# A change to a kernel

A Trainium2 kernel in raw Bass. Each change is traced through the code before it is run; then its result is given, and at the end why.

## The inputs

From the reference program:

~~~python
D_MODEL = 1024
BATCH = 1
SEQ = 256
DEPTH = 1
PLE_DIM = 256
HEAD_DIM = 64
FOX_HEADS = 8
RWKV_HEADS = 8
FOX_WIDTH = FOX_HEADS * HEAD_DIM
RWKV_WIDTH = RWKV_HEADS * HEAD_DIM
MIX_WIDTH = FOX_WIDTH + RWKV_WIDTH
Q_BLOCK = 128
DECAY_LORA = 64
ICLR_LORA = 64
GATE_LORA = 128
FOX_IN = 4 * FOX_WIDTH + FOX_HEADS
RWKV_IN = 3 * RWKV_WIDTH + DECAY_LORA + ICLR_LORA + GATE_LORA
IN_WIDTH = FOX_IN + RWKV_IN
FOX_SPLIT_IDX = (FOX_WIDTH, 2 * FOX_WIDTH, 3 * FOX_WIDTH, 4 * FOX_WIDTH)
RWKV_SPLIT_IDX = (RWKV_WIDTH, 2 * RWKV_WIDTH, 3 * RWKV_WIDTH,
                  3 * RWKV_WIDTH + DECAY_LORA, 3 * RWKV_WIDTH + DECAY_LORA + ICLR_LORA)
N_EXPERTS = 32
TOP_K = 4
EXPERT_FF = 1024
SWIGLU_LIMIT = 7.0
SWIGLU_ALPHA = 1.702
MOE_BLOCK = 256
NORM_EPS = 1e-6
GN_EPS = 64e-5
kernel_name = "fox_rwkv7_hybrid_moe_ple_block"
~~~

The reference program's inputs, by name, type and shape:

~~~text
x: float32 [1, 256, 1024]
p: float32 [1, 1, 256, 256]
mix_norm: float32 [1, 1024]
w_in: float32 [1, 1024, 3848]
fox_f_bias: float32 [1, 8]
fox_q_norm: float32 [1, 64]
fox_k_norm: float32 [1, 64]
rwkv_mu: float32 [1, 1792]
rwkv_w0: float32 [1, 512]
rwkv_w2: float32 [1, 64, 512]
rwkv_a0: float32 [1, 512]
rwkv_a2: float32 [1, 64, 512]
rwkv_g2: float32 [1, 128, 512]
rwkv_k_k: float32 [1, 512]
rwkv_k_a: float32 [1, 512]
rwkv_r_k: float32 [1, 8, 64]
rwkv_ln_w: float32 [1, 512]
rwkv_ln_b: float32 [1, 512]
w_out: float32 [1, 1024, 1024]
moe_norm: float32 [1, 1024]
w_router: float32 [1, 1024, 32]
b_router: float32 [1, 32]
w_gu: float32 [1, 32, 1024, 2048]
b_gu: float32 [1, 32, 2048]
w_down: float32 [1, 32, 1024, 1024]
b_down: float32 [1, 32, 1024]
ple_norm: float32 [1, 1024]
w_ple_gate: float32 [1, 1024, 1024]
w_ple_proj: float32 [1, 256, 1024]
final_norm: float32 [1024]
~~~

## The kernel

This version passes the check below. Parts that the changes do not touch are left out, as marked.

~~~python
from contextlib import ExitStack
# ... lines 2 to 7 stand in the diff
AX = mybir.AxisListType
P = 128
D = 1024
SEQ = 256
TB = SEQ // P
KD = D // P
PLE = 256
HD = 64
NHEAD = 8
NJ = NHEAD * HD // P
CH = 64
NC = SEQ // CH
NE = 32
TOPK = 4
FF = 1024
KF = FF // P
LIMIT = 7.0
SALPHA = 1.702
EPS = 1e-6
GN_EPS = 64e-5
DECAY = 0.6065306597126334
SLOTS = 64
NCH = SEQ // SLOTS
# ... lines 31 to 36 stand in the diff
ZP = [(RW0 + 3 * FOXW, 256), (RW0 + FOXW, PW), (RW0, PW), (RW0 + 2 * FOXW, PW),
      (0, PW), (FOXW, PW), (3 * FOXW, PW), (2 * FOXW, PW)]
NPRE = len(ZP) + 2
Z_PIECE = [0] * 2 + [1] * 4 + [2] * 4 + [3] * 4 + [4] * 4 + [5] * 4 + [6] * 4
NZ = len(Z_PIECE)
N_SHIFT = 14
Z_DONE = [2, 6, 10, 14, 18, 22, 26, NZ + 3]
def layout(spec):
    at, out = 0, {}
    for name, n in spec:
        out[name] = (at, at + n)
        at += n
    return out, at
# ... lines 50 to 56 stand in the diff
LEVELS = range(1, 6)
PE_STEPS = ([f"hT{k}" for k in range(KD)] + ["z0", "z1"] + [f"z{n}" for n in range(2, 6)] + ["uwua"]
            + [f"z{n}" for n in range(6, 10)] + ["g", "ssk"] + [f"z{n}" for n in range(10, 18)] + ["bn"]
            + [f"z{n}" for n in range(18, NZ + 3)]
            + ["vp", "bp", "kp", "qss", "ma", "kss", "mk", "aa"])
def head_steps(h):
    return [f"sc{h}", f"pt{h}", f"o{h}"]
MIX_ORDER = []
for _i, _k in enumerate(LEVELS):
    MIX_ORDER += [("level", _k), ("head", _i)]
for _c in range(NC):
    MIX_ORDER += [("chunk", _c)] + ([("head", 5 + _c)] if 5 + _c < NHEAD else [])
# ... lines 69 to 77 left out
def fox_rwkv7_moe_ple(nc, t, out):
    with ExitStack() as ctx:
        def sb(name, shape, dt=F32):
            return ctx.enter_context(nc.sbuf_tensor(name, shape, dt))
        def sem(name):
            return ctx.enter_context(nc.semaphore(name))
        PS = ctx.enter_context(nc.psum_tensor("PS", [P, 8, 512], F32))
        PSF = PS[:, :, :].rearrange("p b n -> p (b n)")
        ring = sb("ring", [P, NSLOT, KD * PW])
        con = sb("con", [P, NCONST])
        prm = sb("prm", [P, NPARAM])
        xq = sb("xq", [P, TB * D])
        hT = sb("hT", [P, KD, SEQ])
        B = sb("B", [P, 15, D])
        FG = sb("FG", [P, NJ, SEQ])
        FV = sb("FV", [P, TB, FOXW])
        rz = sb("rz", [P, 4, SEQ + 4])
        LZ = sb("LZ", [P, 2, SEQ])
        lora = sb("lora", [P, 2 * FOXW])
        wff = sb("wff", [P, KD, NHEAD])
        wr = sb("wr", [P, KD, NE])
        brt = sb("brt", [P, NE])
        S = sb("S", [P, 2, NJ * HD])
        XU = sb("XU", [P, 2, NJ * HD])
        WC = sb("WC", [P, NJ * NC])
        col = sb("col", [P, 32])
        epsc = sb("epsc", [P, 4])
# ... lines 105 to 112 stand in the diff
            a = PARAM[name][0] + i
            return prm[:, a:a + 1]
        def b4(i):
            return B[:, i, :].rearrange("p (j t) -> p j t", j=NJ)
        def b16(i):
            return B[:, i, :].rearrange("p (g c) -> p g c", g=NJ * NC)
        def bank(b, w=512):
            return PS[:, b, 0:w]
        def banks16(b):
            return PSF[:, b * 512:b * 512 + 1024].rearrange("p (g c) -> p g c", g=16)
        def two(b):
            return PSF[:, b * 512:b * 512 + 1024]
        xs = xq[:, :].rearrange("p (b d) -> p b d", b=TB)
        QT = xq[:, 0:D].rearrange("p (j t) -> p j t", j=NJ)
        KT = xq[:, D:2 * D].rearrange("p (j t) -> p j t", j=NJ)
        hn = B[:, 0:2, :]
        AR = B[:, 10:12, :].rearrange("p a n -> p (a n)").rearrange("p (g s c) -> p g s c", g=16, s=2)
        rzf = rz[:, :, :].rearrange("p a b -> p (a b)")[:, 0:1024]
        att = rz[:, :, :].rearrange("p a b -> p (a b)")[:, 0:768].rearrange("p (s n) -> p s n", s=2)
# ... lines 132 to 154 stand in the diff
        s_vt = sem("gated_projection_done")
        s_x2 = sem("x_again_landed")
        s_gm = sem("moe_gain_landed")
        s_bt = sem("expert_bias_landed")
        s_tail = sem("tail_weights_landed")
        s_pe = sem("tensor_steps_done")
        s_dve = sem("vector_steps_done")
# ... lines 162 to 179 stand in the diff
        s_tact = sem("tail_scalar_steps_done")
        s_out = sem("output_stored")
        def value(names):
            return {n: i + 1 for i, n in enumerate(names)}
        pe_at = value(PE_STEPS)
# ... lines 185 to 195 left out
        DVE_STEPS = (["init", "rstd", "hn"] + [f"hT{k}" for k in range(0, KD, 2)]
# ... lines 197 to 199 left out
                     + ["rs2", "h2"] + [f"h2T{k}" for k in range(0, KD, 2)]
                     + ["lg", "sel", "gr", "rr", "rrT", "valid", "oh", "tabs"])
        ACT_STEPS = (["ssq", "sd"] + [f"hT{k}" for k in range(1, KD, 2)]
# ... lines 203 to 209 stand in the diff
        TACT_STEPS = ["ssq", "sd"] + [f"t{k}" for k in range(1, KD, 2)] + ["gate0", "gate1", "ssq2", "sd2"]
        tpe_at, tdve_at, tact_at = value(TPE_STEPS), value(TDVE_STEPS), value(TACT_STEPS)
        tables = {"dve": (DVE_STEPS, s_dve), "act": (ACT_STEPS, s_act), "pe": (PE_STEPS, s_pe),
                  "tdve": (TDVE_STEPS, s_tdve), "tact": (TACT_STEPS, s_tact), "tpe": (TPE_STEPS, s_tpe)}
        done = dict.fromkeys(tables, 0)
        def finish(ins, who, name):
            names, s = tables[who]
            assert names[done[who]] == name, (who, names[done[who]], name)
            done[who] += 1
            ins.then_inc(s, 1)
        block = ctx.enter_context(nc.Block())
        @block.sync
        def _(sp):
            sp.dma_start(xq[:, :], t["x"]).then_inc(s_in, 16)
            sp.dma_start(con[:, :], t["con"]).then_inc(s_in, 16)
            sp.dma_start(prm[:, :], t["prm"]).then_inc(s_in, 16)
            def piece(n, src, cols):
                sp.dma_start(ring[:, n % NSLOT, 0:KD * cols], src).then_inc(s_slot[n % NSLOT], 16)
            for n in range(NSLOT):
                piece(n, t[f"wz{n}"], ZP[n][1])
                if n == 0:
                    sp.dma_start(lora[:, :], t["lora"]).then_inc(s_aux, 16)
# ... lines 232 to 271 stand in the diff
            sp.wait_ge(s_out, 16 * TB)
        @block.tensor
        def _(pe):
            def fin(mm, name):
                finish(mm, "pe", name)
            ident = c_("ident")
            blk = c_("blk")
            pe.wait_ge(s_in, 48)
            pe.wait_ge(s_dve, dve_at["hn"])
            for k in range(KD):
                if k >= 4:
                    if k % 2:
                        pe.wait_ge(s_act, act_at[f"hT{k - 4}"])
                    else:
                        pe.wait_ge(s_dve, dve_at[f"hT{k - 4}"])
# ... lines 287 to 290 left out
            pe.wait_ge(s_dve, dve_at[f"hT{KD - 2}"])
            def z(n):
                if n >= 4:
                    pe.wait_ge(s_act, act_at[f"z{n - 4}"])
                piece = Z_PIECE[n] if n < NZ else 7
                first = n >= NZ or n == 0 or Z_PIECE[n - 1] != piece
                if first and n != NZ:
                    pe.wait_ge(s_slot[piece % NSLOT], 16 * (piece // NSLOT + 1))
# ... lines 299 to 322 left out
            for j in range(NJ):
                cols = slice((j % 2) * SEQ, (j % 2 + 1) * SEQ)
# ... lines 325 to 335 left out
            pe.wait_ge(s_dve, dve_at["ksq"])
# ... lines 337 to 339 left out
            pe.wait_ge(s_dve, dve_at["bprod"])
# ... lines 341 to 344 left out
            def per_head(b0, lhs, rhs, n=CH):
                for g in range(16):
                    for h2 in range(2):
                        rows = slice(64 * h2, 64 * h2 + 64)
# ... lines 349 to 355 left out
            pe.wait_ge(s_dve, dve_at["tildes"])
# ... lines 357 to 361 left out
            pe.wait_ge(s_dve, dve_at["qsq"])
            pe.wait_ge(s_act, act_at[f"z{NZ + 2}"])
# ... lines 364 to 368 left out
            pe.wait_ge(s_dve, dve_at["ksqf"])
            sums(2, rzf.rearrange("p (j t) -> p j t", j=NJ), "kss")
            pe.wait_ge(s_dve, dve_at["at"])
            fin(per_head(4, blocks(1), ar, 2 * CH), "mk")
            pe.wait_ge(s_dve, dve_at["mk"])
            fin(per_head(4, lambda rows, g: AR[rows, g, 0, :], blocks(4)), "aa")
            def level(k):
                pe.wait_ge(s_dve, dve_at[f"mq{k}"])
# ... lines 377 to 381 left out
            def head(h):
                j, rows = h // 2, slice(64 * (h % 2), 64 * (h % 2) + 64)
                dec = slice(rows.start, rows.start + 40)
                pe.wait_ge(s_dve, dve_at[f"ck{h}"])
# ... lines 386 to 391 left out
                pe.wait_ge(s_dve, dve_at[f"pr{h}"])
# ... lines 393 to 396 left out
                if h % 2 == 0 and h >= 2:
                    pe.wait_ge(s_dve, dve_at[f"o{h - 1}"])
# ... lines 399 to 403 left out
            def chunk(c):
                def both(b0, pairs):
                    for j in range(NJ):
                        g = j * NC + c
                        for h2 in range(2):
                            rows = slice(64 * h2, 64 * h2 + 64)
# ... lines 410 to 419 left out
                if c == 0:
                    pe.wait_ge(s_dve, dve_at["tt5"])
                else:
                    pe.wait_ge(s_dve, dve_at[f"s{c - 1}"])
                    pe.wait_ge(s_act, act_at[f"y{c - 1}"])
                fin(both(4, [(ar_(0), of(S, c % 2)), (blk_(2), blk_(3))]), f"x{c}")
                pe.wait_ge(s_act, act_at[f"x{c}"])
                fin(both(5, [(blk_(14), of(XU, 0))]), f"u{c}")
                pe.wait_ge(s_dve, dve_at[f"u{c}"])
                fin(both(7, [(blk_(6), of(XU, 1)), (blk_(7), blk_(3))]), f"d{c}")
                fin(both(6, [(of(S, c % 2), ar_(1)), (of(XU, 1), blk_(12)), (blk_(3), blk_(13))]), f"y{c}")
            for kind, n in MIX_ORDER:
                {"level": level, "head": head, "chunk": chunk}[kind](n)
            pe.wait_ge(s_act, act_at[f"y{NC - 1}"])
            sums(4, b4(8), "mean")
            pe.wait_ge(s_dve, dve_at["vsq"])
# ... lines 436 to 442 stand in the diff
                    for k in range(KD):
                        mm = pe.matmul(bank(2 * q + b), mixT[:, k, b * P:(b + 1) * P], w[:, k, :],
                                       start=(k == 0), stop=(k == KD - 1))
                    fin(mm, f"xo{2 * q + b}")
            pe.wait_ge(s_dve, dve_at["h2"])
            for k in range(KD):
                if k >= 4:
                    if k % 2:
                        pe.wait_ge(s_act, act_at[f"h2T{k - 4}"])
                    else:
                        pe.wait_ge(s_dve, dve_at[f"h2T{k - 4}"])
                for b in range(TB):
                    mm = pe.transpose(PS[:, 4 + k % 4, b * P:(b + 1) * P], H2[:, b, k * P:(k + 1) * P], ident)
                fin(mm, f"h2T{k}")
            pe.wait_ge(s_act, act_at[f"h2T{KD - 1}"])
            pe.wait_ge(s_dve, dve_at[f"h2T{KD - 2}"])
# ... lines 459 to 463 left out
            pe.wait_ge(s_dve, dve_at["sel"])
# ... lines 465 to 469 left out
            pe.wait_ge(s_dve, dve_at["rr"])
# ... lines 471 to 476 left out
            for b in range(TB):
                mm = pe.matmul(PS[:, 4, 0:1], B[:, 2 + b, 0:P], c_("ones")[:, 0:1], start=(b == 0), stop=(b == 1))
            fin(mm, "count")
            pe.wait_ge(s_dve, dve_at["valid"])
            fin(pe.matmul(PS[:, 5, 0:1], c_("tri"), col[:, 20:21], start=True, stop=True), "pos")
            pe.wait_ge(s_dve, dve_at["oh"])
            pe.wait_ge(s_act, act_at["grT"])
            OH = B[:, 4, 0:IW]
            for b in range(TB):
                mm = pe.matmul(PS[:, 6, b * 64:b * 64 + IW], B[:, 5, b * P:(b + 1) * P], OH, start=True, stop=True)
            fin(mm, "ri")
            for b in range(TB):
                mm = pe.matmul(PS[:, 7, b * 64:b * 64 + IW], B[:, 6, b * P:(b + 1) * P], OH, start=True, stop=True)
            fin(mm, "gi")
# ... lines 491 to 542 stand in the diff
                    for k in range(2):
                        mm = pe.matmul(bank(4 + 2 * b + q), pTt[:, k, b * P:(b + 1) * P],
                                       wproj[:, k, q * 512:(q + 1) * 512], start=(k == 0), stop=(k == 1))
            finish(mm, "tpe", "pp")
            pe.wait_ge(s_tdve, tdve_at["hn"])
            for k in range(KD):
                if k >= 4:
                    if k % 2:
                        pe.wait_ge(s_tact, tact_at[f"t{k - 4}"])
# ... lines 552 to 558 stand in the diff
            for b in range(TB):
                for q in range(2):
                    w = wgate[:, q, :].rearrange("p (k c) -> p k c", k=KD)
                    for k in range(KD):
                        mm = pe.matmul(bank(2 * b + q), hT[:, k, b * P:(b + 1) * P], w[:, k, :],
                                       start=(k == 0), stop=(k == KD - 1))
                finish(mm, "tpe", f"gate{b}")
        @block.scalar
        def _(act):
            chain = [0]
            def link(ins):
                chain[0] += 1
                ins.then_inc(s_al, 1)
                act.wait_ge(s_al, chain[0])
            def fin(ins, name):
                finish(ins, "act", name)
            def pe_done(name):
                act.wait_ge(s_pe, pe_at[name])
            eps = epsc[:, 0:1]
            act.wait_ge(s_in, 48)
            act.wait_ge(s_dve, dve_at["init"])
# ... lines 580 to 588 left out
            def z(n):
                pe_done(f"z{n}")
                if n < N_SHIFT:
                    if n >= 4:
                        act.wait_ge(s_dve, dve_at[f"sh{n - 4}"])
# ... lines 594 to 600 left out
                elif n == NZ:
                    fin(act.activation(tmp8[:, 0, :], PS[0:NHEAD, n % 4, 0:SEQ], ACT.Identity,
                                       bias=p_("fb")[0:NHEAD, :]), f"z{n}")
# ... lines 604 to 607 left out
            act.wait_ge(s_dve, dve_at["sh1"])
# ... lines 609 to 611 left out
            for j in range(NJ):
                cols = slice((j % 2) * SEQ, (j % 2 + 1) * SEQ)
# ... lines 614 to 620 left out
            act.wait_ge(s_dve, dve_at["scan"])
# ... lines 622 to 628 left out
            act.wait_ge(s_dve, dve_at["ffabs"])
# ... lines 630 to 642 left out
            def head(h):
                act.wait_ge(s_dve, dve_at[f"mx{h}"])
# ... lines 645 to 652 left out
            def chunk(c):
# ... lines 654 to 656 left out
                fin(act.activation(b4(8)[:, :, c * CH:(c + 1) * CH], PS[:, 6, 0:256].rearrange("p (j t) -> p j t", j=NJ),
                                   ACT.Copy), f"y{c}")
# ... lines 659 to 661 left out
            fin(act.activation(B[:, 1, :], two(6), ACT.Sqrt, bias=epsc[:, 1:2], scale=1.0 / HD), "gsd")
            act.wait_ge(s_dve, dve_at["xo3"])
            for b in range(TB):
                ins = act.activation(B[:, b, :], xs[:, b, :], ACT.Square, accum_out=col[:, b:b + 1])
            fin(ins, "ssq2")
            act.wait_ge(s_act, act_at["ssq2"])
            fin(act.activation(col[:, 2:4], col[:, 0:2], ACT.Sqrt, bias=eps, scale=1.0 / D), "sd2")
# ... lines 669 to 697 stand in the diff
                finish(ins, "tact", name)
                act.wait_ge(s_tact, tact_at[name])
            act.wait_ge(s_tdve, tdve_at["x3"])
            squares("ssq")
            finish(act.activation(col[:, 2:4], col[:, 0:2], ACT.Sqrt, bias=eps, scale=1.0 / D), "tact", "sd")
            for k in range(1, KD, 2):
                act.wait_ge(s_tpe, tpe_at[f"t{k}"])
# ... lines 705 to 711 stand in the diff
        @block.vector
        def _(v):
            chain = [0]
            def link(ins):
                chain[0] += 1
                ins.then_inc(s_vl, 1)
                v.wait_ge(s_vl, chain[0])
            def fin(ins, name):
                finish(ins, "dve", name)
                v.wait_ge(s_dve, dve_at[name])
            def pe_done(name):
                v.wait_ge(s_pe, pe_at[name])
            def act_done(name):
                v.wait_ge(s_act, act_at[name])
            def tt(o, a, b, op):
                return v.tensor_tensor(o, a, b, op)
# ... lines 728 to 870 left out
            link(tt(B[:, 8, :], B[:, 8, :], B[:, 1, :], ALU.mult))
            for j in range(NJ):
                ins = v.tensor_scalar(b4(8)[:, j, :], b4(8)[:, j, :], p_("ln_w", j), p_("ln_b", j), ALU.mult, ALU.add)
            link(ins)
            link(tt(B[:, 8, :], B[:, 8, :], B[:, 0, :], ALU.add))
            v.memset(S[:, :, :], 0.0)
            fin(tt(mixT[:, NJ:2 * NJ, :], b4(8), b4(5), ALU.mult), "mix")
            v.wait_ge(s_x2, 16)
            for g in range(4):
                pe_done(f"xo{g}")
                q, b = g // 2, g % 2
                dst = xs[:, b, q * 512:(q + 1) * 512]
# ... lines 883 to 889 stand in the diff
            fin(ins, "h2")
# ... lines 891 to 896 stand in the diff
            link(tt(LG, PS[:, 0, 0:2 * NE].rearrange("p (b e) -> p b e", b=TB),
                    brt[:, :].unsqueeze(1).to_broadcast([P, TB, NE]), ALU.add))
            top = B[:, 7, 0:16].rearrange("p (b n) -> p b n", b=TB)
            for b in range(TB):
                ins = v.max(top[:, b, :], R[:, b, :])
            link(ins)
            fin(v.tensor_scalar(col[:, 10:12].unsqueeze(2), top[:, :, 0:1], -1.0, None, ALU.mult), "lg")
            gt, eq, cum = (B[:, 8, a * 64:a * 64 + 64].rearrange("p (b e) -> p b e", b=TB) for a in range(3))
            for b in range(TB):
                v.tensor_scalar(gt[:, b, :], R[:, b, :], top[:, b, 3:4], None, ALU.is_gt)
                ins = v.tensor_scalar(eq[:, b, :], R[:, b, :], top[:, b, 3:4], None, ALU.is_equal)
            link(ins)
# ... lines 909 to 933 left out
            link(v.scalar_tensor_tensor(out=RT, in0=PS[:, 1, 0:2 * NE].rearrange("p (b e) -> p b e", b=TB), scalar=FAR,
                                        in1=SEL, op0=ALU.add, op1=ALU.mult))
            for b in range(TB):
                ins = tt(R[:, 4 + 4 * b:8 + 4 * b, :], RT[:, b, :].unsqueeze(1).to_broadcast([P, NCH, NE]),
                         c_("far").rearrange("p (c e) -> p c e", c=NCH), ALU.add)
            fin(ins, "rr")
            pe_done("rrT")
            fin(v.tensor_copy(B[:, 5, 0:SEQ], PS[:, 2, 0:SEQ]), "rrT")
            pe_done("count")
            fin(v.tensor_scalar(col[:, 20:21], PS[:, 4, 0:1], c_("thr"), None, ALU.is_gt), "valid")
# ... lines 944 to 961 stand in the diff
            W = v.value_load(EI[0:1, NITEM + 1:NITEM + 2], min_val=NE, max_val=NITEM)
            with v.Fori(0, W) as i:
                e = v.value_load(EI[0:1, bass.ds(i, 1)], min_val=0, max_val=NE - 1)
                n = [0]
                def link_i(ins):
# ... lines 967 to 1002 stand in the diff
                ins = tt(dst, bank(g), dst, ALU.add)
            fin_t(ins, "x3")
# ... lines 1005 to 1021 stand in the diff
            for b in range(TB):
                fin_t(v.scalar_tensor_tensor(out=xs[:, b, :], in0=xs[:, b, :], scalar=col[:, 4 + b:5 + b], in1=gfin,
                                             op0=ALU.mult, op1=ALU.mult), f"out{b}")
def constants(np):
    con = np.zeros((P, NCONST), np.float32)
    def put(name, a):
        con[:, CONST[name][0]:CONST[name][1]] = a
    p, f = np.arange(P)[:, None], np.arange(P)[None, :]
    s, t = (p % CH), np.arange(CH)[None, :]
    put("ident", p == f)
    put("blk", p // HD == f // HD)
    put("inclT", s <= t)
    put("strictT", s < t)
    for k in range(6):
        put(f"m{k}T", ((s ^ t) >> k == 1) & (t > s))
    put("m0", ((s ^ t) == 1) & (s > t))
    put("eye", s == t)
    causal = np.where(f <= p, 0.0, -1e30)
    put("causal", np.concatenate([causal, np.zeros((P, P)), causal], 1))
# ... lines 1041 to 1047 stand in the diff
    c = p // NE
    put("thr", np.where(c == 0, -1, SLOTS * c))
    put("eval", p % NE)
    put("far", -(FAR + SLOTS * (f // NE)))
    return con
def kernel(**inputs):
    import numpy as np
    import concourse.bacc as bacc
    from concourse.bass_utils import run_bass_kernel_spmd as run
    a = {k: np.asarray(v) for k, v in inputs.items()}
# ... lines 1058 to 1060 left out
    def cols(w):
# ... lines 1062 to 1074 left out
    prm[0:NHEAD, PARAM["fb"][0]] = a["fox_f_bias"][0]
    w_in = a["w_in"][0]
    host = {"x": chunks(a["x"][0]), "con": constants(np), "prm": prm,
            "lora": np.concatenate([np.concatenate([a["rwkv_w2"][0], a["rwkv_a2"][0]], 0), a["rwkv_g2"][0]], 1),
            "wff": chunks(w_in[:, 4 * FOXW:4 * FOXW + NHEAD]), "wr": chunks(a["w_router"][0]),
            "brt": rep(a["b_router"]), "gmoe": rep(a["moe_norm"]), "gfin": rep(a["final_norm"]),
            "pT": chunks(a["p"][0, 0].T), "wproj": chunks(a["w_ple_proj"][0]),
            "wo": np.stack([chunks(a["w_out"][0][:, q * PW:(q + 1) * PW]) for q in range(2)]),
            "wgate": np.stack([chunks(a["w_ple_gate"][0][:, q * PW:(q + 1) * PW]) for q in range(2)])}
    for n, (c0, w) in enumerate(ZP):
        host[f"wz{n}"] = chunks(w_in[:, c0:c0 + w])
# ... lines 1086 to 1093 stand in the diff
        w = np.ascontiguousarray(w)
        arrays[f"in_{name}"] = w
        t[name] = nc.dram_tensor(f"in_{name}", w.shape, mybir.dt.from_np(w.dtype), kind="ExternalInput").ap()
    out = nc.dram_tensor("out_0", (SEQ, D), F32, kind="ExternalOutput").ap()
    fox_rwkv7_moe_ple(nc, t, out.rearrange("(b p) d -> p b d", p=P))
    r = run(nc, [arrays], core_ids=[0])
    return r.results[0]["out_0"].reshape(1, SEQ, D)
~~~

## The check

Each version is built for the chip and then run in the instruction-level simulator with its race detector on. The run must end, and the outputs must be finite and agree with the reference within bounds. A version can fail by a data race, a semaphore race, a deadlock, NaN or inf, wrong values, a read of memory that it has not written, or a refusal by the build. The simulator fills memory that was never written with NaN and refuses most reads of bytes that still belong to an earlier tile.

## Change 1, to the kernel above

~~~diff
--- before.py
+++ after.py
@@ -2,6 +2,7 @@
 import concourse.bass as bass
 from concourse import mybir
 F32 = mybir.dt.float32
+F16 = mybir.dt.float16
 I32 = mybir.dt.int32
 ALU = mybir.AluOpType
 ACT = mybir.ActivationFunctionType
@@ -31,6 +32,9 @@
 NITEM = NE + SEQ * TOPK // SLOTS
 IW = NITEM + 1
 NSLOT = 6
+NRAW = 3
+WSCALE = 64.0
+MARKS = 3
 PW = 512
 FAR = 1000.0
 FOXW, RW0 = NHEAD * HD, 4 * NHEAD * HD + NHEAD
@@ -50,7 +54,7 @@
 CONST, NCONST = layout([("ident", P), ("blk", P), ("inclT", CH), ("strictT", CH), ("m0", CH)]
                        + [(f"m{k}T", CH) for k in range(6)]
                        + [("eye", CH), ("causal", 3 * P), ("reset", SEQ), ("tri", P), ("ones", SEQ),
-                          ("iota_s", SLOTS), ("delta", NHEAD), ("iota_i", IW), ("thr", 1), ("eval", 1),
+                          ("iota_s", 2 * SLOTS), ("delta", NHEAD), ("iota_i", IW), ("thr", 1), ("eval", 1),
                           ("far", P)])
 PARAM, NPARAM = layout([("mix", KD), ("ple", KD), ("mu", N_SHIFT), ("w0", NJ), ("a0", NJ), ("k_k", NJ),
                         ("k_a", NJ), ("r_k", NJ), ("ln_w", NJ), ("ln_b", NJ), ("qn", 1), ("kn", 1), ("fb", 1)])
@@ -105,8 +109,8 @@
         EI = sb("EI", [1, 64], I32)
         RI = sb("RI", [P, IW, TB])
         GI = sb("GI", [P, IW, TB])
-        bcur = sb("bcur", [P, 24])
-        bT = FG[:, :, :].rearrange("p a b -> p (a b)")[:, 0:NE * 24].rearrange("p (e n) -> p e n", n=24)
+        bcur = sb("bcur", [P, 16])
+        bT = FG[:, :, :].rearrange("p a b -> p (a b)")[:, 0:NE * 16].rearrange("p (e n) -> p e n", n=16)
         def c_(name):
             return con[:, CONST[name][0]:CONST[name][1]]
         def p_(name, i=0):
@@ -132,23 +136,30 @@
         lzf = LZ[:, :, :].rearrange("p a b -> p (a b)")[:, 0:384]
         mixT = hT
         H2 = B[:, 10:12, :]
+        H3 = B[:, 12:14, :]
         h2T = B[:, 0:2, :].rearrange("p a n -> p (a n)").rearrange("p (k t) -> p k t", k=KD)
-        gmoe = B[:, 12, :]
+        gmoe = B[:, 14, :]
         wgate = B[:, 0:8, :].rearrange("p (q a) n -> p q (a n)", q=2)
         wproj = B[:, 8:10, :]
-        pTt = B[:, 13, 0:512].rearrange("p (k t) -> p k t", k=2)
-        gfin = B[:, 14, :]
+        pTt = B[:, 14, 0:512].rearrange("p (k t) -> p k t", k=2)
+        gfin = B[:, 10, :]
+        bdn = ring[0:NE, NRAW, 0:D]
         ht2 = hT[:, :, :].rearrange("p a b -> p (a b)")
         e_g, e_s, e_l, e_act = (ht2[:, 512 * a:512 * a + 512] for a in range(4))
         fv2 = FV[:, :, :].rearrange("p a b -> p (a b)")
-        xg = fv2[:, 0:512].rearrange("p (k t) -> p k t", k=KD)
-        e_y = rzf[:, 0:512]
-        PM, PG = (fv2[:, a:a + TB * SLOTS].rearrange("p (b t) -> p b t", b=TB) for a in (512, 768))
-        GTs = rzf[0:SLOTS, 512:1024].rearrange("p (s t) -> p s t", s=2)
+        def half(ap):
+            return ap.bitcast(F16)
+        HH = half(B[:, 12, :]).rearrange("p (b d) -> p b d", b=TB)
+        HL = half(B[:, 13, :]).rearrange("p (b d) -> p b d", b=TB)
+        xh, xl, ah, al = (half(fv2[:, a:a + 256]) for a in (0, 256, 512, 768))
+        PM = half(rzf[:, 0:TB * SLOTS // 2]).rearrange("p (b t) -> p b t", b=TB)
+        PG = rzf[:, 128:128 + 2 * TB * SLOTS].rearrange("p (b t) -> p b t", b=TB)
+        GTs = rzf[:, 512:768]
+        ysb = B[:, 11, 0:512]
+        zpad = B[:, 11, 512:1024]
         CQ, CK, CKh = lora[:, 0:SEQ], lora[:, SEQ:2 * SEQ], lora[:, 2 * SEQ:3 * SEQ]
         tmp8 = B[0:8, 13, 0:768].rearrange("p (s t) -> p s t", s=3)
         R = B[:, 9, 0:24 * NE].rearrange("p (s e) -> p s e", e=NE)
-        ysb = B[0:SLOTS, 12, :]
         s_in = sem("inputs_landed")
         s_aux = sem("small_weights_landed")
         s_slot = [sem(f"slot{i}_landed") for i in range(NSLOT)]
@@ -162,18 +173,19 @@
         s_act = sem("scalar_steps_done")
         s_vl = sem("vector_op_done")
         s_al = sem("scalar_op_done")
+        s_hi = sem("high_parts_split")
+        s_lo = sem("low_parts_split")
         s_used = sem("expert_pieces_used")
+        s_sel = sem("selection_built")
         s_gath = sem("tokens_gathered")
-        s_xg = sem("gathered_tokens_in_sbuf")
+        s_xh = sem("gathered_high_parts")
+        s_xl = sem("gathered_low_parts")
+        s_gtp = sem("gate_matrix_transposed")
         s_gt = sem("gate_matrix_in_sbuf")
-        s_sel = sem("selection_built")
         s_glu = sem("glu_clamped")
         s_sig = sem("glu_sigmoid_done")
         s_eact = sem("expert_activation_done")
-        s_ps6 = sem("glu_bank_free")
-        s_yb = sem("expert_output_biased")
-        s_yt = sem("expert_output_transposed")
-        s_ys = sem("expert_output_in_sbuf")
+        s_ysb = sem("expert_output_in_sbuf")
         s_scat = sem("expert_output_added")
         s_tpe = sem("tail_tensor_steps_done")
         s_tdve = sem("tail_vector_steps_done")
@@ -203,7 +215,7 @@
                      + [f"z{n}" for n in range(6)] + ["lz", "swaa"] + [f"z{n}" for n in range(6, 10)] + ["nk", "exps", "g"]
                      + [f"z{n}" for n in range(10, NZ + 3)]
                      + ["ffe", "ffl", "vp", "bp", "kp", "qrs", "krs"] + mixa
-                     + ["gsd", "ssq2", "sd2"] + [f"h2T{k}" for k in range(1, KD, 2)] + ["lex", "grT"])
+                     + ["gsd", "ssq2", "sd2"] + [f"h2T{k}" for k in range(1, KD, 2)] + ["hh", "lex", "grT"])
         dve_at, act_at = value(DVE_STEPS), value(ACT_STEPS)
         TPE_STEPS = ["pp"] + [f"t{k}" for k in range(KD)] + ["gate0", "gate1"]
         TDVE_STEPS = ["x3", "rstd", "hn"] + [f"t{k}" for k in range(0, KD, 2)] + ["x40", "x41", "rstd2", "out0", "out1"]
@@ -232,40 +244,38 @@
                     sp.dma_start(wff[:, :, :], t["wff"].rearrange("p (k n) -> p k n", k=KD)).then_inc(s_aux, 16)
                     sp.dma_start(wr[:, :, :], t["wr"].rearrange("p (k n) -> p k n", k=KD)).then_inc(s_aux, 16)
                     sp.dma_start(brt[:, :], t["brt"]).then_inc(s_aux, 16)
-            for n in range(NSLOT, NPRE):
-                last = Z_DONE[n - NSLOT] - 1
-                sp.wait_ge(s_pe, pe_at[f"z{last}"])
-                if n < len(ZP):
-                    piece(n, t[f"wz{n}"], PW)
-                else:
-                    piece(n, t["wo"][n - len(ZP)], PW)
-            for q in range(6):
-                n = NPRE + q
-                k = n - NSLOT
-                sp.wait_ge(s_pe, pe_at[f"z{Z_DONE[k] - 1}"] if k < len(ZP) else pe_at["xo1" if k == len(ZP) else "xo3"])
-                piece(n, t["we"][0, q], PW)
-                if q == 3:
-                    sp.wait_ge(s_pe, pe_at[f"sc{NHEAD - 1}"])
-                    sp.dma_start(xq[:, :], t["x"]).then_inc(s_x2, 16)
-                    sp.wait_ge(s_pe, pe_at[f"y{NC - 1}"])
-                    sp.dma_start(gmoe, t["gmoe"]).then_inc(s_gm, 16)
-                    sp.wait_ge(s_dve, dve_at[f"o{NHEAD - 1}"])
-                    sp.dma_start(bT.rearrange("p e n -> p (e n)"), t["bT"]).then_inc(s_bt, 16)
-            sp.wait_ge(s_pe, pe_at["logits"])
+            for n, slot, before in ((6, 0, 1), (7, 1, 5), (8, 4, 17), (9, 5, 21)):
+                sp.wait_ge(s_pe, pe_at[f"z{before}"])
+                src = t[f"wz{n}"] if n < len(ZP) else t["wo"][n - len(ZP)]
+                sp.dma_start(ring[:, slot, :], src).then_inc(s_slot[slot], 16)
+            for q, before in ((0, 25), (1, NZ + 2), (2, 9)):
+                sp.wait_ge(s_pe, pe_at[f"z{before}"])
+                sp.dma_start(ring[:, q, :], t["we"][0, q]).then_inc(s_slot[q], 16)
+            sp.wait_ge(s_pe, pe_at[f"sc{NHEAD - 1}"])
+            sp.dma_start(xq[:, :], t["x"]).then_inc(s_x2, 16)
+            sp.wait_ge(s_dve, dve_at[f"o{NHEAD - 1}"])
+            sp.dma_start(bT.rearrange("p e n -> p (e n)"), t["bT"]).then_inc(s_bt, 16)
+            sp.wait_ge(s_pe, pe_at[f"y{NC - 1}"])
+            sp.dma_start(gmoe, t["gmoe"]).then_inc(s_gm, 16)
+            sp.dma_start(bdn, t["bdn"]).then_inc(s_gm, 16)
+            sp.wait_ge(s_dve, dve_at["lg"])
+            sp.dma_start(pTt.rearrange("p k t -> p (k t)"), t["pT"]).then_inc(s_tail, 16)
+            sp.dma_start(gfin, t["gfin"]).then_inc(s_tail, 16)
             sp.wait_ge(s_dve, dve_at["tabs"])
+            sp.wait_ge(s_used, 1)
             for q in range(2):
                 sp.dma_start(wgate[:, q, :], t["wgate"][q]).then_inc(s_tail, 16)
             sp.dma_start(wproj.rearrange("p a n -> p (a n)"), t["wproj"]).then_inc(s_tail, 16)
-            sp.dma_start(pTt.rearrange("p k t -> p (k t)"), t["pT"]).then_inc(s_tail, 16)
-            sp.dma_start(gfin, t["gfin"]).then_inc(s_tail, 16)
+            for q in range(3, 6):
+                sp.wait_ge(s_lo, q - 2)
+                sp.dma_start(ring[:, q - 3, :], t["we"][0, q]).then_inc(s_slot[q - 3], 16)
             W = sp.value_load(EI[0:1, NITEM + 1:NITEM + 2], min_val=NE, max_val=NITEM)
             with sp.Fori(1, W) as i:
                 e = sp.value_load(EI[0:1, bass.ds(i, 1)], min_val=0, max_val=NE - 1)
                 for q in range(6):
-                    sp.wait_ge(s_used, 6 * i - 5 + q)
-                    slot = (NPRE + q) % NSLOT
-                    sp.dma_start(ring[:, slot, :], t["we"][bass.ds(e, 1), q, :, :].rearrange("a p n -> (a p) n"))\
-                        .then_inc(s_slot[slot], 16)
+                    sp.wait_ge(s_lo, 6 * i + q - 2)
+                    sp.dma_start(ring[:, q % NRAW, :], t["we"][bass.ds(e, 1), q, :, :].rearrange("a p n -> (a p) n"))\
+                        .then_inc(s_slot[q % NRAW], 16)
             for b in range(TB):
                 sp.wait_ge(s_tdve, tdve_at[f"out{b}"])
                 sp.dma_start(out[:, b, :], xs[:, b, :]).then_inc(s_out, 16)
@@ -436,7 +446,7 @@
             sums(6, b4(1), "var")
             pe.wait_ge(s_dve, dve_at["mix"])
             for q in range(2):
-                slot = (len(ZP) + q) % NSLOT
+                slot = 4 + q
                 pe.wait_ge(s_slot[slot], 32)
                 w = ring[:, slot, :].rearrange("p (k c) -> p k c", k=KD)
                 for b in range(TB):
@@ -491,52 +501,71 @@
             pe.matmul(PS[0:1, 1, 0:IW], c_("eval"), OH, start=True, stop=True)
             fin(pe.matmul(PS[0:1, 1, NITEM + 1:NITEM + 2], col[:, 20:21], c_("ones")[:, 0:1], start=True, stop=True), "ei")
             pe.wait_ge(s_dve, dve_at["tabs"])
-            for g in range(4):
-                pe.matmul(bank(g), S[:, 0, 0:P], S[:, 0:2, :].rearrange("p a b -> p (a b)"),
-                          start=True, stop=True)
+            pe.wait_ge(s_gm, 32)
+            for b in range(TB):
+                for q in range(2):
+                    mm = pe.matmul(bank(2 * q + b), B[0:NE, 6, b * P:(b + 1) * P], bdn[:, q * 512:(q + 1) * 512],
+                                   start=True, stop=True)
+            for n in range(MARKS):
+                mm = pe.matmul(bank(4), zpad[:, 0:P], zpad, start=True, stop=True)
+                mm.then_inc(s_used, 1)
             def gather(n):
                 pe.wait_ge(s_sel, n)
                 for k in range(KD):
-                    for b in range(TB):
-                        pe.matmul(PS[:, 4, k * SLOTS:(k + 1) * SLOTS], H2[:, b, k * P:(k + 1) * P],
-                                  PM[:, b, :], start=(b == 0), stop=(b == 1))
+                    for a, src in enumerate((HH, HL)):
+                        for b in range(TB):
+                            mm = pe.matmul(PS[:, 6, k * SLOTS:(k + 1) * SLOTS], src[:, b, k * P:(k + 1) * P],
+                                           PM[:, b, :], start=(a + b == 0), stop=(a + b == 2))
+                mm.then_inc(s_gath, 1)
+            def scatter():
                 for b in range(TB):
-                    mm = pe.transpose(PS[0:SLOTS, 5, b * P:(b + 1) * P], PG[:, b, :], ident)
-                mm.then_inc(s_gath, 1)
+                    for q in range(2):
+                        rows = slice(64 * q, 64 * q + 64)
+                        mm = pe.matmul(bank(2 * q + b), GTs[rows, b * P:(b + 1) * P], ysb[rows, :],
+                                       start=False, stop=False, skip_group_check=True)
+                mm.then_inc(s_scat, 1)
+            def parts(q):
+                w = half(ring[:, NRAW + q % NRAW, :]).rearrange("p (s k c) -> p s k c", s=2, k=KD)
+                return w[:, 0], w[:, 1]
             gather(1)
             W = pe.value_load(EI[0:1, NITEM + 1:NITEM + 2], min_val=NE, max_val=NITEM)
             with pe.Fori(0, W) as i:
-                pe.wait_ge(s_xg, i + 1)
-                for q in range(6):
-                    slot = (NPRE + q) % NSLOT
-                    w = ring[:, slot, :].rearrange("p (k c) -> p k c", k=KD)
-                    if q == 4:
-                        gather(i + 2)
-                        pe.wait_ge(s_eact, i + 1)
-                    pe.wait_ge(s_slot[slot], 16 * i + 16 * (3 if slot < 4 else 2))
+                pe.wait_ge(s_xl, i + 1)
+                for q in range(4):
+                    wh, wl = parts(q)
+                    pe.wait_ge(s_lo, 6 * i + q + 1)
                     for f in range(4):
                         n = (q % 2) * 4 + f
-                        o = PS[:, (6, 7, 6)[q // 2], n * SLOTS:(n + 1) * SLOTS]
+                        o = PS[:, 6 + q // 2, n * SLOTS:(n + 1) * SLOTS]
+                        cols = slice(f * P, (f + 1) * P)
                         for k in range(KD):
-                            rhs = xg[:, k, :] if q < 4 else e_act[:, k * SLOTS:(k + 1) * SLOTS]
-                            mm = pe.matmul(o, w[:, k, f * P:(f + 1) * P], rhs, start=(k == 0), stop=(k == KD - 1))
+                            slots = slice(k * SLOTS, (k + 1) * SLOTS)
+                            pe.matmul(o, wh[:, k, cols], xh[:, slots], start=(k == 0), stop=False)
+                            pe.matmul(o, wh[:, k, cols], xl[:, slots], start=False, stop=False)
+                            mm = pe.matmul(o, wl[:, k, cols], xh[:, slots], start=False, stop=(k == KD - 1))
                     mm.then_inc(s_used, 1)
-                pe.wait_ge(s_yb, i + 1)
-                pe.wait_ge(s_xg, i + 2)
-                for n in range(KD):
-                    o = PS[0:SLOTS, 4 + n // 4, (n % 4) * P:(n % 4 + 1) * P]
-                    if n == 0:
-                        pe.matmul(o, e_y[:, 0:SLOTS], ident, start=True, stop=True)
-                    else:
-                        mm = pe.transpose(o, e_y[:, n * SLOTS:(n + 1) * SLOTS], ident)
-                mm.then_inc(s_yt, 1)
-                pe.wait_ge(s_ys, 2 * i + 2)
+                pe.wait_ge(s_glu, i + 1)
+                gather(i + 2)
+                pe.wait_ge(s_ysb, i + 1)
                 pe.wait_ge(s_gt, i + 1)
+                scatter()
                 for b in range(TB):
-                    for q in range(2):
-                        mm = pe.matmul(bank(2 * q + b), GTs[:, 0, b * P:(b + 1) * P],
-                                       ysb[:, q * 512:(q + 1) * 512], start=False, stop=False, skip_group_check=True)
-                mm.then_inc(s_scat, 1)
+                    mm = pe.transpose(PS[:, 5, b * P:(b + 1) * P], PG[:, b, :], ident)
+                mm.then_inc(s_gtp, 1)
+                pe.wait_ge(s_eact, i + 1)
+                for q in range(4, 6):
+                    wh, wl = parts(q)
+                    pe.wait_ge(s_lo, 6 * i + q + 1)
+                    o = PS[64 * (q - 4):64 * (q - 4) + 64, 4, :]
+                    for k in range(KF):
+                        slots = slice(k * SLOTS, (k + 1) * SLOTS)
+                        pe.matmul(o, ah[:, slots], wh[:, k, :], start=(k == 0), stop=False)
+                        pe.matmul(o, ah[:, slots], wl[:, k, :], start=False, stop=False)
+                        mm = pe.matmul(o, al[:, slots], wh[:, k, :], start=False, stop=(k == KF - 1))
+                    mm.then_inc(s_used, 1)
+            pe.wait_ge(s_ysb, W + 1)
+            pe.wait_ge(s_gt, W + 1)
+            scatter()
             pe.wait_ge(s_tail, 80)
             for b in range(TB):
                 for q in range(2):
@@ -552,7 +581,7 @@
                     else:
                         pe.wait_ge(s_tdve, tdve_at[f"t{k - 4}"])
                 for b in range(TB):
-                    mm = pe.transpose(PS[:, k % 4, b * P:(b + 1) * P], H2[:, b, k * P:(k + 1) * P], ident)
+                    mm = pe.transpose(PS[:, k % 4, b * P:(b + 1) * P], H3[:, b, k * P:(k + 1) * P], ident)
                 finish(mm, "tpe", f"t{k}")
             pe.wait_ge(s_tact, tact_at[f"t{KD - 1}"])
             pe.wait_ge(s_tdve, tdve_at[f"t{KD - 2}"])
@@ -669,29 +698,40 @@
             for k in range(1, KD, 2):
                 pe_done(f"h2T{k}")
                 fin(act.activation(h2T[:, k, :], PS[:, 4 + k % 4, 0:SEQ], ACT.Copy), f"h2T{k}")
+            fin(act.activation(HH[:, :, :].rearrange("p b d -> p (b d)"), H2.rearrange("p b d -> p (b d)"), ACT.Copy),
+                "hh")
             act.wait_ge(s_dve, dve_at["lg"])
             for b in range(TB):
                 ins = act.activation(R[:, 20 + b, :], R[:, b, :], ACT.Exp, bias=col[:, 10 + b:11 + b])
             fin(ins, "lex")
             pe_done("grT")
             fin(act.activation(B[:, 6, 0:SEQ], PS[:, 3, 0:SEQ], ACT.Copy), "grT")
-            def take():
-                ins = act.activation(xg[:, :, :].rearrange("p k t -> p (k t)"), bank(4), ACT.Copy)
-                ins.then_inc(s_xg, 1)
-            act.wait_ge(s_gath, 1)
-            act.activation(GTs[:, 0, :], PS[0:SLOTS, 5, 0:SEQ], ACT.Copy).then_inc(s_gt, 1)
-            take()
+            def gathered(n):
+                act.wait_ge(s_gath, n)
+                act.activation(xh, bank(6), ACT.Copy).then_inc(s_xh, 1)
+            def output(n):
+                act.wait_ge(s_used, n)
+                act.activation(ysb, bank(4), ACT.Copy, scale=1.0 / WSCALE).then_inc(s_ysb, 1)
+            gathered(1)
             W = act.value_load(EI[0:1, NITEM + 1:NITEM + 2], min_val=NE, max_val=NITEM)
             with act.Fori(0, W) as i:
+                def high(q):
+                    act.wait_ge(s_slot[q % NRAW], 32 * i + 16 * ((2, 2, 1)[q % NRAW] + q // NRAW + 1))
+                    act.wait_ge(s_used, 6 * i + q + MARKS - 2)
+                    act.activation(half(ring[:, NRAW + q % NRAW, 0:2048]), ring[:, q % NRAW, :], ACT.Copy,
+                                   scale=WSCALE).then_inc(s_hi, 1)
+                high(0)
+                high(1)
+                output(6 * i + MARKS)
+                high(2)
+                high(3)
                 act.wait_ge(s_glu, i + 1)
                 act.activation(e_s, e_g, ACT.Sigmoid, scale=SALPHA).then_inc(s_sig, 1)
-                act.wait_ge(s_used, 6 * i + 4)
-                act.wait_ge(s_gath, i + 2)
-                take()
-                act.wait_ge(s_yt, i + 1)
-                act.activation(ysb[:, 0:512], PS[0:SLOTS, 4, :], ACT.Copy).then_inc(s_ys, 1)
-                act.wait_ge(s_scat, i + 1)
-                act.activation(GTs[:, 0, :], GTs[:, 1, :], ACT.Copy).then_inc(s_gt, 1)
+                high(4)
+                act.wait_ge(s_used, 6 * i + 4 + MARKS)
+                gathered(i + 2)
+                high(5)
+            output(6 * W + MARKS)
             def squares(name):
                 for b in range(TB):
                     ins = act.activation(ht2[:, b * D:(b + 1) * D], xs[:, b, :], ACT.Square, accum_out=col[:, b:b + 1])
@@ -705,7 +745,7 @@
                 finish(act.activation(hT[:, k, :], bank(k % 4, SEQ), ACT.Copy, scale=p_("ple", k)), "tact", f"t{k}")
             for b in range(TB):
                 act.wait_ge(s_tpe, tpe_at[f"gate{b}"])
-                finish(act.activation(H2[:, b, :], two(2 * b), ACT.Sigmoid), "tact", f"gate{b}")
+                finish(act.activation(H3[:, b, :], two(2 * b), ACT.Sigmoid), "tact", f"gate{b}")
             act.wait_ge(s_tdve, tdve_at["x41"])
             squares("ssq2")
             finish(act.activation(col[:, 2:4], col[:, 0:2], ACT.Sqrt, bias=eps, scale=1.0 / D), "tact", "sd2")
@@ -883,7 +923,7 @@
                 fin(tt(dst, bank(g), dst, ALU.add), f"xo{g}")
             act_done("sd2")
             fin(v.reciprocal(col[:, 4:6], col[:, 2:4]), "rs2")
-            v.wait_ge(s_gm, 16)
+            v.wait_ge(s_gm, 32)
             for b in range(TB):
                 ins = v.scalar_tensor_tensor(out=H2[:, b, :], in0=xs[:, b, :], scalar=col[:, 4 + b:5 + b], in1=gmoe,
                                              op0=ALU.mult, op1=ALU.mult)
@@ -891,6 +931,8 @@
             for k in range(0, KD, 2):
                 pe_done(f"h2T{k}")
                 fin(v.tensor_copy(h2T[:, k, :], PS[:, 4 + k % 4, 0:SEQ]), f"h2T{k}")
+            act_done("hh")
+            link(tt(HL, H2, HH, ALU.subtract))
             pe_done("logits")
             v.wait_ge(s_aux, 64)
             LG = R[:, 0:2, :]
@@ -944,18 +986,23 @@
             pe_done("pos")
             link(v.tensor_copy(col[:, 21:22], PS[:, 5, 0:1]))
             fin(v.tensor_scalar(B[:, 4, 0:IW], c_("iota_i"), col[:, 21:22], col[:, 20:21], ALU.is_equal, ALU.mult), "oh")
+            v.memset(zpad, 0.0)
+            v.memset(GTs, 0.0).then_inc(s_gt, 1)
             pe_done("ei")
             v.tensor_copy(RI[:, :, :], PS[:, 6, 0:128].rearrange("p (b i) -> p i b", b=TB)[:, 0:IW, :])
             v.tensor_copy(GI[:, :, :], PS[:, 7, 0:128].rearrange("p (b i) -> p i b", b=TB)[:, 0:IW, :])
             fin(v.tensor_copy(EI[0:1, 0:NITEM + 2], PS[0:1, 1, 0:NITEM + 2]), "tabs")
+            def tab(T, i, b):
+                return T[:, i, b:b + 1] if isinstance(i, int) else T[:, bass.ds(i, 1), b]
             def select(i):
                 for b in range(TB):
-                    r, g = (RI[:, i, b:b + 1], GI[:, i, b:b + 1]) if isinstance(i, int) else \
-                        (RI[:, bass.ds(i, 1), b], GI[:, bass.ds(i, 1), b])
-                    v.tensor_scalar(PM[:, b, :], c_("iota_s"), r, None, ALU.is_equal)
-                    ins = v.tensor_scalar(PG[:, b, :], c_("iota_s"), r, g, ALU.is_equal, ALU.mult)
+                    ins = v.tensor_scalar(PM[:, b, :], c_("iota_s")[:, 0:SLOTS], tab(RI, i, b), None, ALU.is_equal)
                 ins.then_inc(s_sel, 1)
+            def gathered(n):
+                v.wait_ge(s_xh, n)
+                tt(xl, bank(6), xh, ALU.subtract).then_inc(s_xl, 1)
             select(0)
+            gathered(1)
             v.wait_ge(s_bt, 16)
             base = chain[0]
             LINKS = 6
@@ -967,36 +1014,49 @@
                     n[0] += 1
                     ins.then_inc(s_vl, 1)
                     v.wait_ge(s_vl, i * LINKS + (base + n[0]))
-                link_i(v.tensor_copy(bcur[:, :].unsqueeze(1), bT[:, bass.ds(e, 1), :]))
+                def low(q):
+                    hi, lo = (half(ring[:, NRAW + q % NRAW, a:a + 2048]) for a in (0, 2048))
+                    v.wait_ge(s_hi, 6 * i + q + 1)
+                    v.scalar_tensor_tensor(out=lo, in0=ring[:, q % NRAW, :], scalar=WSCALE, in1=hi,
+                                           op0=ALU.mult, op1=ALU.subtract).then_inc(s_lo, 1)
+                def bias(a, o, b0):
+                    return v.scalar_tensor_tensor(
+                        out=o.rearrange("p (k t) -> p k t", k=KD), in0=bank(b0).rearrange("p (k t) -> p k t", k=KD),
+                        scalar=1.0 / WSCALE, in1=bcur[:, a:a + KD].unsqueeze(2).to_broadcast([P, KD, SLOTS]),
+                        op0=ALU.mult, op1=ALU.add)
+                low(0)
+                low(1)
+                v.tensor_copy(bcur[:, :].unsqueeze(1), bT[:, bass.ds(e, 1), :])
                 v.wait_ge(s_gath, i + 1)
                 select(i + 1)
-                def bias(a, o, b0):
-                    return tt(o.rearrange("p (k t) -> p k t", k=KD), bank(b0).rearrange("p (k t) -> p k t", k=KD),
-                              bcur[:, a:a + KD].unsqueeze(2).to_broadcast([P, KD, SLOTS]), ALU.add)
-                v.wait_ge(s_used, 6 * i + 2)
+                for b in range(TB):
+                    ins = v.tensor_scalar(PG[:, b, :], c_("iota_s"), tab(RI, i, b), tab(GI, i, b),
+                                          ALU.is_equal, ALU.mult)
+                link_i(ins)
+                low(2)
+                v.wait_ge(s_used, 6 * i + 2 + MARKS)
                 link_i(bias(0, e_g, 6))
-                ins = v.tensor_scalar(e_g, e_g, LIMIT, None, ALU.min)
-                ins.then_inc(s_glu, 1)
+                v.tensor_scalar(e_g, e_g, LIMIT, None, ALU.min).then_inc(s_glu, 1)
+                low(3)
+                low(4)
                 v.wait_ge(s_sig, i + 1)
-                link_i(tt(e_s, e_g, e_s, ALU.mult))
-                v.wait_ge(s_used, 6 * i + 4)
+                tt(e_s, e_g, e_s, ALU.mult)
+                v.wait_ge(s_used, 6 * i + 4 + MARKS)
                 link_i(bias(KD, e_l, 7))
                 link_i(v.tensor_scalar(e_l, e_l, LIMIT, -LIMIT, ALU.min, ALU.max))
-                v.scalar_tensor_tensor(out=e_act, in0=e_l, scalar=1.0, in1=e_s, op0=ALU.add, op1=ALU.mult)\
-                    .then_inc(s_eact, 1)
-                v.wait_ge(s_gath, i + 2)
-                v.wait_ge(s_gt, i + 1)
-                link_i(v.tensor_copy(GTs[:, 1, :], PS[0:SLOTS, 5, 0:SEQ]))
-                v.wait_ge(s_used, 6 * i + 6)
-                bias(2 * KD, e_y, 6).then_inc(s_yb, 1)
-                v.wait_ge(s_yt, i + 1)
-                v.tensor_copy(ysb[:, 512:1024], PS[0:SLOTS, 5, :]).then_inc(s_ys, 1)
-                assert n[0] == LINKS
+                link_i(v.scalar_tensor_tensor(out=e_act, in0=e_l, scalar=1.0, in1=e_s, op0=ALU.add, op1=ALU.mult))
+                link_i(v.tensor_copy(ah, e_act))
+                tt(al, e_act, ah, ALU.subtract).then_inc(s_eact, 1)
+                gathered(i + 2)
+                v.wait_ge(s_gtp, i + 1)
+                v.wait_ge(s_scat, i + 1)
+                v.tensor_copy(GTs, PS[:, 5, 0:SEQ]).then_inc(s_gt, 1)
+                low(5)
+                assert n[0] == LINKS, n
             def fin_t(ins, name):
                 finish(ins, "tdve", name)
                 v.wait_ge(s_tdve, tdve_at[name])
-            v.wait_ge(s_scat, W)
-            v.wait_ge(s_gath, W + 1)
+            v.wait_ge(s_scat, W + 1)
             for g in range(4):
                 q, b = g // 2, g % 2
                 dst = xs[:, b, q * 512:(q + 1) * 512]
@@ -1005,17 +1065,17 @@
             v.wait_ge(s_tact, tact_at["sd"])
             fin_t(v.reciprocal(col[:, 4:6], col[:, 2:4]), "rstd")
             for b in range(TB):
-                ins = v.tensor_scalar(H2[:, b, :], xs[:, b, :], col[:, 4 + b:5 + b], None, ALU.mult)
+                ins = v.tensor_scalar(H3[:, b, :], xs[:, b, :], col[:, 4 + b:5 + b], None, ALU.mult)
             fin_t(ins, "hn")
             for k in range(0, KD, 2):
                 v.wait_ge(s_tpe, tpe_at[f"t{k}"])
                 fin_t(v.tensor_scalar(hT[:, k, :], bank(k % 4, SEQ), p_("ple", k), None, ALU.mult), f"t{k}")
             for b in range(TB):
                 v.wait_ge(s_tact, tact_at[f"gate{b}"])
-                ins = tt(H2[:, b, :], two(4 + 2 * b), H2[:, b, :], ALU.mult)
+                ins = tt(H3[:, b, :], two(4 + 2 * b), H3[:, b, :], ALU.mult)
                 ins.then_inc(s_vt, 1)
                 v.wait_ge(s_vt, b + 1)
-                fin_t(tt(xs[:, b, :], xs[:, b, :], H2[:, b, :], ALU.add), f"x4{b}")
+                fin_t(tt(xs[:, b, :], xs[:, b, :], H3[:, b, :], ALU.add), f"x4{b}")
             v.wait_ge(s_tact, tact_at["sd2"])
             fin_t(v.reciprocal(col[:, 4:6], col[:, 2:4]), "rstd2")
             v.wait_ge(s_tail, 80)
@@ -1041,7 +1101,7 @@
     put("reset", np.broadcast_to(np.arange(SEQ)[None, :] % CH != 0, (P, SEQ)))
     put("tri", p < f)
     put("ones", 1.0)
-    put("iota_s", np.arange(SLOTS)[None, :])
+    put("iota_s", np.arange(2 * SLOTS)[None, :] % SLOTS)
     h = np.arange(NHEAD)[None, :]
     put("delta", (p % 64 == h) | (p % 64 == h + 32))
     put("iota_i", np.arange(IW)[None, :])
@@ -1086,8 +1146,8 @@
     gu = a["w_gu"][0].reshape(NE, KD, P, 4, PW).transpose(0, 3, 2, 1, 4).reshape(NE, 4, P, KD * PW)
     dn = a["w_down"][0].reshape(NE, KF, P, 2, PW).transpose(0, 3, 2, 1, 4).reshape(NE, 2, P, KF * PW)
     host["we"] = np.concatenate([gu, dn], 1)
-    bias = np.concatenate([a["b_gu"][0], a["b_down"][0]], 1).reshape(NE, 24, P).transpose(2, 0, 1)
-    host["bT"] = np.ascontiguousarray(bias.reshape(P, NE * 24))
+    host["bT"] = np.ascontiguousarray(a["b_gu"][0].reshape(NE, 16, P).transpose(2, 0, 1).reshape(P, NE * 16))
+    host["bdn"] = a["b_down"][0]
     nc = bacc.Bacc("TRN2", target_bir_lowering=False, num_devices=1)
     arrays, t = {}, {}
     for name, w in host.items():
~~~

### Trace

1. Hunks in order.
- Adds `F16`, `NRAW = 3`, `WSCALE`, `MARKS = 3`; `iota_s` widens to 128 columns.
- `bcur` and `bT` shrink from 24 to 16 columns.
- New views: `H3` = B12:14, `gmoe` = B14, `pTt` = B14, `gfin` = B10, `bdn` = ring slot 3, `HH`/`HL` = fp16 views of B12/B13, `xh, xl, ah, al` in `FV`, `PM, PG, GTs` in `rz`, `ysb`/`zpad` in B11.
- Semaphores added: `s_hi, s_lo, s_xh, s_xl, s_gtp, s_ysb`. `ACT_STEPS` gains `hh`.
- SP: pieces 6 to 9 go to slots 0, 1, 4, 5. Expert pieces go to raw slots 0 to 2. Tail loads move.
- PE: `wo` is read from slots 4 and 5; a bias matmul seeds banks 0 to 3; three marks; new gather, scatter and fp16 loop; the tail uses `H3`.
- ACT: `hh`, `gathered`, `output`, `high`. DVE: `HL`, memsets, `low`, new loop.
- Host: `iota_s`, `bT`, `bdn`.

2. Slot counts before the loop. Slot 0 receives wz0, wz6, we0: 48. Slot 1 receives wz1, wz7, we1: 48. Slot 2 receives wz2, we2: 32. Slots 4 and 5 receive two pieces each: 32, matching `pe.wait_ge(s_slot[slot], 32)`.
`high` waits for `32*i + 16*((2,2,1)[q%3] + q//3 + 1)`. At i=0 that is 48, 48, 32, 64, 64, 48. Each trip adds two loads per slot, so 32 more. The counts agree.
Piece releases follow `Z_PIECE`: piece 0 ends at z1, 1 at z5, 4 at z17, 5 at z21, 6 at z25, 7 at z28, 2 at z9. These equal the `before` values. Slot 3 (piece 3, last z13) is free well before the `bdn` load at `y3`.

3. Raw slot reuse. Piece N = 6i+q overwrites piece N−3, which is free once `low` of N−3 is done, at `s_lo` = N−2. SP waits `6*i + q - 2`, and `q - 2` for the first expert. Since `low` waits on `s_hi`, ACT's read is covered too.

4. Split slot reuse. `s_used` holds 3 after the marks, and piece N brings it to N+4. Writing split piece N needs piece N−3 consumed: N+1. `high` waits `6*i + q + MARKS - 2` = N+1, exact.
At i=0, `high(0)` waits for 1. That mark follows the bias matmuls that read `bdn` in slot 3 and the `xo` matmuls that read slots 4 and 5. The Trainium skill, "TensorE: Matmul & The Clock Gate", states that matmuls start and end in program order, so these reads are finished.

5. Deadlock, trip 0. ACT runs `high(0)`, `high(1)`, `output(3)` on the marks, then `high(2)` at `s_used` 3. `high(3)` needs 4, PE q0, which needs `s_lo` 1 and `s_xl` 1; DVE supplies both early.
DVE `bias(0)` needs 5 (q1), then raises `s_glu`. `low(4)` needs `high(4)`, which comes after the sigmoid and needs only `s_glu` and `s_used` 5. PE q3 needs `low(3)`. `gather(2)` needs `s_glu` and `s_sel` 2. The scatter needs `s_ysb` 1 and `s_gt` 1, both available.
`high(5)` needs 6 and slot 2 at 48, which SP releases at `s_lo` 3. PE q5 needs `low(5)`, the last DVE instruction of the trip, behind `s_xh` 2, `s_gtp` 1 and `s_scat` 1, all earlier on PE. No cycle appears.
After the last trip `output(6W+3)` raises `s_ysb` to W+1, the final scatter raises `s_scat` to W+1, and DVE's wait is met.

6. Legality. Gather and expert matmuls take fp16 on both operands. Scatter, bias and mark matmuls take fp32 on both. The down output `PS[64:128, 4, :]` starts at partition 64, a legal column position. The scatter's `GTs[rows]` and `ysb[rows]` start at the same partition.
Do two row tiles share a bank? In the scatter, q=0 writes banks 0 and 1 and q=1 writes banks 2 and 3, so they stay apart. `PG[:, b, :]` is 128×128 thanks to the doubled `iota_s`. No refusal is visible in the printed lines.

7. B10 and B11. `H2` = B10:12 is read by `hh` and by `tt(HL, H2, HH)`. That instruction is linked before `lg`, and the `gfin` load waits on `lg`. `zpad` is cleared later on DVE, after PE's `h2T` reads. `pTt` overwrites `gmoe` only after `h2`. These close.
The `zpad` memset has no increment; PE reads it after `tabs`, a later DVE step. The order rests on DVE queue order plus that later increment.

8. DVE neighbours in the loop. The old code linked `tensor_copy(bcur ...)`. It is now unlinked, but `link_i(ins)` on `PG` waits on a later instruction before `bias`. `lo` reads `hi` behind `s_hi`. `al` reads `ah` after a link.

9. The product `e_s`. The old line was `link_i(tt(e_s, e_g, e_s, ALU.mult))`; now it is a plain `tt`. Its reader, the `e_act` instruction, comes two links later. Its input `e_g` is covered by `s_sig`, which follows `s_glu`. Closed.

10. `PG` to PE. Previously `PG` was written inside `select`, and its last write raised `s_sel`. Now it is written separately and linked only on `s_vl`. PE's transpose comes after `pe.wait_ge(s_glu, i + 1)`, and `s_glu` is raised after that link, so it is ordered. The overwrite in trip i+1 follows DVE's `s_gtp` wait.

11. PSUM bank 6. Gather n is read by ACT (`xh`), then DVE (`xl`) behind `s_xh`. PE's q0 waits on `s_xl`. The next gather waits on `s_glu`, after `bias(0)`. ACT overwrites `xh` after `s_used` 6i+7; DVE's earlier read of `xh` precedes that through `s_xl`.
Bank 7: `bias(KD)` of trip i precedes `s_eact`, which PE awaits before trip i+1. Bank 4: q4 follows the `s_ysb` i+1 wait. Bank 5: the transpose follows `s_gt` i+1.
`ysb` is rewritten at `s_used` 6i+3, from q5 of trip i−1, which follows the scatter that read it.

12. `e_s` and `e_g` across trips. ACT's sigmoid of trip i+1 waits on `s_glu`, after DVE's reads of trip i. `bias(0)` of trip i+1 follows `s_used`, and DVE has already waited on `s_sig`. `ah` and `al` are rewritten after `s_used` 6(i+1)+7. All ordered.

13. First gather. It reads `HH` and `HL` after `tabs`, and writes bank 6, whose `RI` copy precedes `tabs`. `start=(a + b == 0)` is true only for the first matmul of each k. `stop=(a + b == 2)` is true only for the last. Clearing the bank's bits leaves finished columns intact.

14. Banks 0 to 3. The bias matmul contracts `B[0:NE, 6]`, taken as expert-by-token gates, with `bdn`. The lines that lay out `grT` are left out. It is also the lhsT of `gi`, with rows c·32+e; if each chunk block held the full gates, rows 0 to 31 give the right bias. SP's `wgate` load over B0:8 waits on `s_used` 1, after that read. The tail's `H3` writes over `HH`/`HL` follow `s_scat` W+1.

15. `s_tail`. `wproj` overwrites B8:10 after `tabs`; PE waits for all 80. `s_gm` is awaited at its full 32. No partial wait on a shared DMA semaphore remains.

16. Values. The hi/lo fp16 split with scale 64 keeps about 22 bits, and `1/WSCALE` is applied in `bias` and `output`. The first scatter adds zero times zero.

17. Weighing. No fault follows from the printed lines. The riskiest new access is `high` writing slots 3 to 5 under PE's reads, closed by `act.wait_ge(s_used, 6 * i + q + MARKS - 2)`. Residual risks are the unlinked DVE memset in step 7 and the unseen `grT` layout. The forecast is a pass.

Verdict before the run: it passes the check (chance of passing: 60 in 100).

### Result

The version passed the check.

## Why change 1 passed

A near version failed with a data race:

~~~text
RaceCondition: Single-core race (core 0)
WRITE(B) without proper synchronization with prior op READ(B) which is PE instruction #1342, but this WRITE is only synchronized with PE instructions through #1340. The current op is SDMA packets on HWDGE queue of SP (qSPDynamicHW) engines 0,1,2,3,4,5,6,7,8,9,10,11,12,13,14,15 (#27 on engine 0).
Prior Instruction I-1653 :  PE Matmult out=[dt.float32@PS_set+1024:[[4096, 128], [1, 512]]] in=[dt.float32@ring_set+12800:[[24576, 32], [1, 512]], dt.float32@B_set+6144:[[15360, 32], [1, 128]]] start_tensor_calc=True stop_tensor_calc=True tile_size=(32, 128) tile_position=(0, 0) 
[cut]
~~~

From that version to this one:

~~~diff
--- before.py
+++ after.py
@@ -263,4 +263,5 @@
             sp.dma_start(gfin, t["gfin"]).then_inc(s_tail, 16)
             sp.wait_ge(s_dve, dve_at["tabs"])
+            sp.wait_ge(s_used, 1)
             for q in range(2):
                 sp.dma_start(wgate[:, q, :], t["wgate"][q]).then_inc(s_tail, 16)
~~~

The easiest place to break is SP's tail load `sp.dma_start(wgate[:, q, :], t["wgate"][q])`. `wgate` covers `B[:, 0:8, :]`, so it overwrites B6. The change adds a reader of B6 after `tabs`: the four bias matmuls on `B[0:NE, 6, b * P:(b + 1) * P]` and `bdn`. In the earlier kernel the printed PE reads of B0 to B7 ended with step `ei`, so waiting for `tabs` was enough. Now PE and SP pass `tabs` together.

The near version failed there. I-1653 is the second bias matmul (b = 0, q = 1): `B_set+6144` is 6 × 1024, `ring_set+12800` is 3 × 4096 + 512, and `PS_set+1024` is bank 2. The write comes from SP's queue, and of SP's loads only `wgate[:, 1, :]`, which covers B4 to B7, writes B6.

The deciding rule, from the message: a DMA write must be ordered after every earlier read of its bytes. `sp.wait_ge(s_used, 1)` supplies that order. The first mark matmul raises `s_used` and follows the bias matmuls on PE. The Trainium skill, "TensorE: Matmul & The Clock Gate", states that matmuls start and end in program order. Without the wait, a chip could feed gate weights into the bias product; not run on a chip.

The trace in hindsight. Step 14 decided it, naming the `s_used` 1 wait before the `wgate` load. Step 17 ranked `high` as riskiest instead.

Step 5 says `high(4)` needs "only `s_glu` and `s_used` 5"; it also waits for slot 1 at 64, loaded after `s_lo` 2. Step 5 also calls `s_xh` 2 "earlier on PE"; ACT raises it in `gathered(i + 2)`, after `s_used` 7 and `s_gath` 2, which closes no cycle. Step 13 says stop is "true only for the last"; that holds only because a + b = 2 occurs once, at a = 1, b = 1, so it stands.

Step 14 rested on the left-out `grT` layout, step 2 partly on left-out `z` lines; the pass settles both for these inputs. Step 7's unlinked `zpad` memset raised no race in the simulator, which settles nothing about the chip.

To carry over. When a change adds a reader of a buffer after the step that a later DMA waits on before overwriting it, check that the DMA also waits on an increment carried by the new reader, by a later compute instruction of its engine, or by a drain after it.
